# A change to a kernel

A Trainium2 kernel in raw Bass. Each change is traced through the code before it is run; then its result is given, and at the end why.

## The inputs

From the reference program:

~~~python
D_MODEL = 1024
BATCH = 1
SEQ = 128
DEPTH = 2
DEC_BATCH = 1
DEC_SEQ = 512
PAST_LEN = 128
GRID_W = 64
H_A = 4
Q_RANK = 192
KV_RANK = 128
NOPE_A = 64
ROPE_A = 32
V_A = 64
H_B = 4
P_B = 64
G_B = 2
N_B = 64
D_CONV = 5
SSD_CHUNK = 128
D_B = H_B * P_B
CONV_CH = D_B + 2 * G_B * N_B
H_C = 4
K_C = 64
V_C = 64
HGRN_CHUNK = 16
D_C = H_C * V_C
H_D = 4
KV_D = 2
G_D = H_D // KV_D
HD_D = 64
WINDOW = 128
ATTN_BLOCK = 128
ROPE_BASE = 10000.0
D_MIX = H_A * V_A + D_B + D_C + H_D * HD_D
D_FF = 2816
N_SUB = 3
ALPHA = (2 * DEPTH) ** 0.25
BETA = (8 * DEPTH) ** -0.25
EPS = 1e-6
F_MIN = 1e-6
IN_SIZES = (Q_RANK, KV_RANK, ROPE_A,
            D_B, CONV_CH, 2 * H_B,
            H_C * K_C, 2 * H_C * K_C, D_C, D_C,
            H_D * HD_D, KV_D * HD_D, KV_D * HD_D)
D_IN = sum(IN_SIZES)
IN_SPLITS = tuple(int(v) for v in np.cumsum(IN_SIZES)[:-1])
F32 = jnp.float32
NEG = -1e30
kernel_name = 'hybrid_diffusion_prefix_trunk_step'
~~~

The reference program's inputs, by name, type and shape:

~~~text
x_prompt: float32 [1, 128, 1024]
x_sample: float32 [1, 512, 1024]
cache_a_ckv: float32 [1, 2, 128, 128]
cache_a_krope: float32 [1, 2, 128, 32]
state_b_ssm: float32 [1, 2, 2, 4, 64, 64]
state_c_hgrn: float32 [1, 2, 2, 4, 64, 64]
cache_d_k: float32 [1, 2, 128, 2, 64]
cache_d_v: float32 [1, 2, 128, 2, 64]
c: float32 [1, 1024]
c_ctx: float32 [1024]
w_mod: float32 [2, 1024, 9216]
b_mod: float32 [2, 9216]
ln_g: float32 [2, 3, 1024]
ln_b: float32 [2, 3, 1024]
ffn_w_gu: float32 [2, 2, 1024, 5632]
ffn_w_down: float32 [2, 2, 2816, 1024]
w_in: float32 [2, 1024, 2920]
w_out: float32 [2, 1024, 1024]
mla_q_norm: float32 [2, 192]
mla_kv_norm: float32 [2, 128]
mla_w_uq: float32 [2, 192, 384]
mla_w_ukv: float32 [2, 128, 512]
ssd_conv_w: float32 [2, 5, 512]
ssd_conv_b: float32 [2, 512]
ssd_a_log: float32 [2, 2, 4]
ssd_dt_bias: float32 [2, 2, 4]
ssd_d: float32 [2, 2, 4]
ssd_norm: float32 [2, 256]
hgrn_lb_logits: float32 [2, 2, 256]
hgrn_norm: float32 [2, 256]
gqa_sink: float32 [2, 4]
~~~

## The kernel

This version passes the check below. Parts that the changes do not touch are left out, as marked.

~~~python
from contextlib import ExitStack
import itertools
import numpy as np
import concourse.bass as bass
from concourse import mybir
from concourse.alu_op_type import AluOpType as ALU
F32 = mybir.dt.float32
F32R = mybir.dt.float32r
I32 = mybir.dt.int32
ACT = mybir.ActivationFunctionType
AX_X = mybir.AxisListType.X
P = 128
D_MODEL, DEPTH, LAT, CTX, PAST = 1024, 2, 512, 128, 128
TOK = LAT + CTX
EXT = TOK + PAST
KT_M = D_MODEL // P
# ... lines 17 to 25 left out
H_A, NOPE, ROPE, V_A, Q_RANK, KV_RANK = 4, 64, 32, 64, 192, 128
QK_A = NOPE + ROPE
TAPS = 5
NCH = TOK // P
LEVELS = 7
# ... lines 31 to 46 left out
FIRST = {name: j for j, name in enumerate(FIRST_JOBS)}
# ... lines 48 to 52 left out
def constants():
# ... lines 54 to 63 left out
    def rope(dim):
# ... lines 65 to 68 left out
        for a, pos in enumerate((row, col)):
# ... lines 70 to 80 left out
    cos, sin, swap = rope(ROPE)
    ca, sa, pa = np.ones((QK_A, LAT)), np.zeros((QK_A, LAT)), np.zeros((QK_A, QK_A))
    ca[NOPE:], sa[NOPE:], pa[NOPE:, NOPE:] = cos, sin, swap
# ... lines 84 to 92 left out
    for lev in range(1, LEVELS + 1):
        m = 2 ** (lev - 1)
        same = i[:, None] // (2 * m) == i[None, :] // (2 * m)
        masks.append(same & (i[:, None] // m != i[None, :] // m))
    put("masks", np.concatenate([np.asarray(m, np.float32) for m in masks], 1))
    put("eps", np.full((P, 1), EPS))
    return np.concatenate(parts, 1).astype(np.float32), at
# ... lines 100 to 106 stand in the diff
    for kind in "AD":
        for t in (0, 1, 2, 3, None):
            for h in range(4):
                if t is None:
                    units.append(dict(kind=kind, h=h, q=LAT, lo=4, hi=5, cache=False, t=None, tiles=[4]))
# ... lines 112 to 115 left out
    return number, loaded, job, units
FIRST_MODS, RING_MODS, RING_AT = (0, 2, 1, 3, 4, 5), (10, 11, 13, 15), {0: 10, 2: 11, 4: 13, 6: 15}
# ... lines 118 to 126 left out
def mod_order():
# ... lines 128 to 132 left out
    return {x: n for n, x in enumerate(order)}
def per_layer(loaded, job):
    n = dict(par_load=16 * N_SMALL, pool_load=16, par_turned=1, par_ready=1, w_hi=2 * FFN_JOBS, w_lo=2 * FFN_JOBS,
             f_done=2 * FFN_JOBS, h_hi=16, h_lo=16, product=2 * FT, hid_hi=2 * FT, hid_lo=2 * FT, gated=2 * FT, modded=24,
             p_done=len(FIRST_JOBS), done=len(job), mean_ready=3, x_summed=3, settled=18, squared=24, sq_added=21, s_summed=3,
             delta_ready=3, delta_copied=3, dsq_ready=3, v_ready=3, var_ready=3, rstd=3, affine=24, normed=8, pads=1, conv_in=4, conv_out=4, conv_done=4, sm_out=1, xb_turned=NCH,
             xb_copied=NCH, dt_turned=1, dt_step=6, adt_ready=1, cum_done=1, ex_ready=1, skip_ready=1, ws_ready=1, s0_copied=1,
             rb_ready=2 * NCH, bz_ready=4, d_done=NCH, cb_done=NCH, e_done=NCH, cbm_done=NCH, sc_ready=2 * NCH, vd_ready=1, xs_ready=3,
             pv_ssd=NCH, y_added=NCH, st_done=1, st_used=1, st_ready=1, inter_done=4, inter_used=4, y_gated=1, y_sq=1, ms_ready=1,
             ssd_rstd=1, y_normed=1, y_turned=1, gla_act=1, level_k=1, att_done=24, att_used=24, exps=4 * LEVELS,
# ... lines 143 to 149 stand in the diff
    pairs = dict(freed=jobs, f_freed=[FFN_JOBS, FFN_JOBS], raw_loaded=[32 * FFN_JOBS, 32 * FFN_JOBS],
                 p_freed=[len(FIRST_JOBS[p::2]) for p in range(2)], w_used=[len(names) for names in SLOT_FILLS],
                 w_loaded=[per_slot[-1] for per_slot in loaded])
    return [{**{x: l * k for x, k in n.items()}, **{x: [l * k for k in ks] for x, ks in pairs.items()}} for l in range(DEPTH)]
def trunk_kernel(nc, a, consts, const_at):
    number, loaded_at, job, units = plan_layer()
    offsets, mod_at = per_layer(loaded_at, job), mod_order()
    with ExitStack() as ctx:
# ... lines 158 to 183 left out
        with ExitStack() as mixers:
# ... lines 185 to 188 left out
            MIX = mixed[:].rearrange("p (k t) -> p k t", k=KT_M)
            W = msb("w_slots", 2 * SLOT)[:].rearrange("p (s c) -> p s c", s=2)
            arena = msb("arena", ARENA)
# ... lines 192 to 211 left out
        for l in range(DEPTH):
            for pair in GATE_MODS.values():
                for n, i in enumerate(pair):
                    MOD_AT[l, i] = arena[:, (n + 1) * FG * TOK - SLOT:(n + 1) * FG * TOK]
            for pair in (ffn_mods(l, 0), norm_mods(l, 0), ffn_mods(l, 2), norm_mods(l, 2)):
                for n, x in enumerate(pair):
# ... lines 218 to 224 left out
        Q, KF, KB, PF, SE, SI, PB = (view(i * 1280, 2, TOK) for i in range(7))
# ... lines 226 to 233 left out
        Y, SQ, RB = SE, PB, view(15360, 2, TOK)
# ... lines 235 to 237 left out
        BZ = [arena[:, 8320:8320 + TOK], MIX[:, 7]]
# ... lines 239 to 251 left out
        SQA, CKN, CQN = view(0, 2, TOK), arena[:, TOK:TOK + EXT], view(TOK + EXT, 2, TOK)
        KVR, RA = RS[:], [MIX[:, 7], arena[:, 3 * TOK + EXT:4 * TOK + EXT]]
        KR = mixed[:, 0:EXT]
        CQ = [MIX[:, 6], KR[0:64, 0:TOK]]
        QA, KA = view(6656, 4, TOK), view(9216, 4, EXT)
# ... lines 257 to 260 left out
        QD, KD = view(17920, 2, TOK), arena[:, 19200:19200 + EXT]
        VD_LAT = view(19200 + EXT, 4, P)
        VD_CTX = NEWROWS[:, 2 * P + QK_A:3 * P + QK_A]
# ... lines 264 to 270 left out
        masks = cc("masks").bitcast(I32).rearrange("p (l n) -> p l n", l=LEVELS)
# ... lines 272 to 279 left out
        names = ("par_load pool_load par_turned par_ready "
                 "w_hi w_lo f_done h_hi h_lo product hid_hi hid_lo modded "
                 "done gated mean_ready x_summed settled squared sq_added s_summed delta_ready delta_copied dsq_ready v_ready var_ready rstd "
                 "affine normed p_done "
                 "pads conv_in conv_out conv_done sm_out xb_turned xb_copied dt_turned dt_step adt_ready cum_done ex_ready "
                 "skip_ready ws_ready s0_copied rb_ready bz_ready d_done cb_done e_done cbm_done sc_ready vd_ready xs_ready pv_ssd "
                 "y_added st_done st_used st_ready inter_done inter_used y_gated y_sq ms_ready ssd_rstd y_normed y_turned "
# ... lines 287 to 293 stand in the diff
        s = {n: sem(n) for n in names.split()}
        w_loaded = [sem("w_loaded_even"), sem("w_loaded_odd")]
        w_used = [sem("w_used_even"), sem("w_used_odd")]
        freed = [sem("freed_even"), sem("freed_odd")]
        p_freed = [sem("p_freed_even"), sem("p_freed_odd")]
# ... lines 299 to 308 left out
            def link(ins):
                count[0] += 1
                ins.then_inc(signal, 1)
                eng.wait_ge(signal, count[0])
# ... lines 313 to 316 left out
        def bc(ap, shape):
            return ap.broadcast_to(shape)
        rotated = [(KR[0:QK_A, 0:LAT], QK_A)] + [(QD[:, i, 0:LAT], P) for i in range(2)] + [(KD[:, 0:LAT], P)]
        rotated += [(QA[0:QK_A, h, 0:LAT], QK_A) for h in range(4)]
        blockctx = ctx.enter_context(nc.Block())
        @blockctx.sync
        def _(sp):
# ... lines 324 to 355 left out
            def load_params(l):
# ... lines 357 to 380 left out
                sp.dma_start(CKT[:, P + NOPE:P + QK_A], a["cache_a_krope"][0, l]).then_inc(small, 16)
# ... lines 382 to 384 left out
            for l in range(DEPTH):
# ... lines 386 to 394 left out
                def fill_ffn(sub):
                    w_dn = a["ffn_w_down"][l, sub // 2].rearrange("(k p) c -> p k c", p=P)
                    mods = [*ffn_mods(l, sub), *norm_mods(l, sub)]
                    for g in range(2):
# ... lines 399 to 416 left out
                        for m in range(KT_M):
# ... lines 418 to 420 left out
                            for k0, k1 in ((0, 6), (6, FG)):
                                sp.dma_start(dst[:, k0:k1], w_dn[:, g * FG + k0:g * FG + k1, m * P:(m + 1) * P])\
                                    .then_inc(raw_loaded[n % 2], 16)
                            if g == 1 and mods:
# ... lines 425 to 427 left out
                                elif m == 3:
                                    fill_mod(*mods[1])
                                elif m == 6:
                                    sp.wait_ge(mod_row, mod_at[mods[0]] + 1)
                                    fill_mod(*mods[2])
                                elif m == 7:
# ... lines 434 to 440 left out
                fill("bcs", [(w[:, :, 0:256], w_in[:, :, C_BC:C_BC + 256]), (w[:, :, 256:320], w_in[:, :, P:Q_RANK]),
                             (w[:, :, 320:352], w_in[:, :, C_KR:C_KR + ROPE]), (w[:, :, 352:360], w_in[:, :, C_DT:C_DT + 8])])
# ... lines 443 to 458 left out
                sp.wait_ge(s["mixed_ready"], o["mixed_ready"] + 2)
# ... lines 460 to 472 left out
                sp.wait_ge(s["new_ready"], o["new_ready"] + 1)
# ... lines 474 to 476 left out
                sp.dma_start(a["out_krope"][0, l], NEWROWS[:, 2 * P + NOPE:2 * P + QK_A]).then_inc(s["small_store"], 16)
# ... lines 478 to 493 left out
        def _(pe):
# ... lines 495 to 538 left out
            for l in range(DEPTH):
                o = offsets[l]
                def slot_free(j):
                    if j >= 2:
                        pe.wait_ge(freed[j % 2], o["freed"][j % 2] + j // 2)
# ... lines 544 to 546 left out
                def product(out, pairs):
                    for i, (lhs, rhs) in enumerate(pairs):
                        ins = mm(out, lhs, rhs, start=i == 0, stop=i == len(pairs) - 1)
                    return ins
                def dense(name, w, c0, m, src, kt, last=False):
                    j = job[name]
# ... lines 553 to 557 left out
                def used(at):
                    pe.wait_ge(s["done"], o["done"] + dense_count[0])
                    pe.sem_inc(w_used[at], 1)
# ... lines 561 to 576 left out
                def side_used(name):
                    pe.wait_ge(s["side_done"], o["side_done"] + SIDE.index(name) + 1)
                    pe.sem_inc(w_used[0], 1)
# ... lines 580 to 586 left out
                def first_rows(name, w, c0, chunks):
                    j = FIRST[name]
                    pe.wait_ge(p_freed[j % 2], o["p_freed"][j % 2] + j // 2)
                    for i, c in enumerate(chunks):
# ... lines 591 to 593 left out
                def first_used(name, at):
                    pe.wait_ge(s["p_done"], o["p_done"] + FIRST[name] + 1)
                    pe.sem_inc(w_used[at], 1)
                dense_count = [0]
                def run(name, *args):
                    dense(name, *args)
                    dense_count[0] = job[name] + 1
# ... lines 601 to 604 left out
                def ffn(sub):
                    def split_product(b0, par, c0, width, hi, lo, kt, last_hidden=0):
# ... lines 607 to 611 left out
                        for i, (hf, k) in enumerate(order):
# ... lines 613 to 729 left out
                def turn_xb():
                    pe.wait_ge(s["conv_done"], o["conv_done"] + 3)
                    for c in range(NCH):
# ... lines 733 to 735 left out
                        for i, src in enumerate((XT[:, 0, cols], XT[:, 1, cols], BB[:, cols])):
                            ins = nc.tensor.transpose(banks[:, 6 + c % 2, i * P:(i + 1) * P], src, ident)
                        ins.then_inc(s["xb_turned"], 1)
                def turn_dt():
                    pe.wait_ge(s["sm_out"], o["sm_out"] + 1)
                    for c in range(NCH):
                        ins = nc.tensor.transpose(banks[:, 4 + c // 4, (c % 4) * P:(c % 4) * P + N_SM], KR[0:N_SM, c * P:(c + 1) * P],
# ... lines 743 to 790 left out
                def carried(c):
# ... lines 792 to 794 left out
                    elif c == 1:
# ... lines 796 to 857 left out
                pe.wait_ge(s["mixed_ready"], o["mixed_ready"] + 1)
# ... lines 859 to 861 left out
                for lev in range(LEVELS + 1):
                    if lev == 0:
                        pe.wait_ge(s["level_k"], o["level_k"] + 1)
                    else:
                        pe.wait_ge(s["prods"], o["prods"] + 3 * lev)
                    q, k = (QL[lev % 2] if lev else Q), KL[lev % 2]
                    for c in range(NCH):
                        pair = c // 2
                        if lev and c % 2 == 0:
                            pe.wait_ge(s["att_used"], o["att_used"] + 3 * lev - 2 + pair)
# ... lines 872 to 878 left out
                    for name in SIDE_AT[lev]:
# ... lines 880 to 882 left out
                        if name[1]:
                            for x in sorted(RING_AT):
                                if x < lev:
                                    pe.wait_ge(mod_done, mod_at[l, RING_AT[x]] + 1)
# ... lines 887 to 889 left out
                    if lev in RING_AT:
                        i = RING_AT[lev]
                        weights(f"mod{i}")
                        pe.wait_ge(s["side_freed"], o["side_freed"] + max(SIDE.index(x) for r in SIDE_AT[0:lev + 1] for x in r if x[1]) + 1)
                        mod_rows(l, i, 7)
# ... lines 895 to 909 stand in the diff
                    for d in range(4):
                        c = 4 if t == 3 else (t, 3 - t)[d // 2]
                        ct = d % 2
                        ins = mm(banks[:, 4 + t % 2, d * P:(d + 1) * P], KTOK[:, c, d, :], V[:, c, ct * P:(ct + 1) * P], start=True, stop=True)
# ... lines 914 to 916 left out
                j = job["msq"]
                pe.wait_ge(s["aq_sq"], o["aq_sq"] + 2)
# ... lines 919 to 929 left out
                j = job["mskv"]
                pe.wait_ge(s["cs_used"], o["cs_used"] + 4)
                pe.wait_ge(s["aq_sq"], o["aq_sq"] + 3)
                for b, t0, n in SEGS:
# ... lines 934 to 939 stand in the diff
                    for c in range(NCH):
                        out = banks[:, b0 + ct, c * P:(c + 1) * P] if c < 4 else banks[:, b0 + 2, ct * P:(ct + 1) * P]
                        for hh in range(2):
                            h = 2 * ct + hh
                            ins = mm(out[64 * hh:64 * hh + 64], V[:, c, h * 64:(h + 1) * 64], ATT[c // 2][:, hh, c % 2, ct, :],
                                     start=True, stop=c == 4, skip_group_check=True)
                        if c < 4:
                            cols = slice(c * P, (c + 1) * P)
                            mm(out, SIN[:, c, ct, :], PF[:, ct, cols], start=False, stop=False, skip_group_check=True)
                            ins = mm(out, SIN[:, c, 2 + ct, :], SI[:, ct, cols], start=False, stop=True, skip_group_check=True)
                ins.then_inc(s["done"], 1)
                pe.wait_ge(s["side_freed"], o["side_freed"] + len(SIDE))
                pe.wait_ge(s["akv_norm"], o["akv_norm"] + 1)
                nc.tensor.transpose(banks[:, 7, 0:P], CKT[:, 0:P], ident)
                nc.tensor.transpose(banks[0:QK_A, 7, P:2 * P], CKT[:, P:P + QK_A], ident)
                nc.tensor.transpose(banks[:, 7, 2 * P:3 * P], CKT[:, 2 * P:3 * P], ident).then_inc(s["cache_turned"], 1)
                pe.wait_ge(s["aq_norm"], o["aq_norm"] + 2)
                def group_squares():
                    pe.wait_ge(s["ysq"], o["ysq"] + 1)
                    j = job["ms1"]
# ... lines 960 to 964 left out
                def rotate(n):
                    ap, rows = rotated[n]
                    if n >= 1:
                        pe.wait_ge(s["rot_used"], o["rot_used"] + n)
                    if n >= 4:
                        j = job[f"q{n - 4}"]
                        pe.wait_ge(freed[j % 2], o["freed"][j % 2] + j // 2 + 1)
                    mm(banks[0:rows, 6, :], (cc("swap_a", QK_A) if rows == QK_A else cc("swap_d")), ap, start=True, stop=True).then_inc(s["rot_done"], 1)
                for h in range(4):
                    j = job[f"q{h}"]
                    slot_free(j)
                    cols = slice(h * QK_A, (h + 1) * QK_A)
                    for b, t0, n in SEGS:
                        out = banks[0:QK_A, slot(j) + b, 0:n]
                        mm(out, W_UQ[:, 0, cols], CQN[:, 0, t0:t0 + n], start=True, stop=False)
                        ins = mm(out, W_UQ[0:64, 1, cols], CQN[0:64, 1, t0:t0 + n], start=False, stop=True)
                    ins.then_inc(s["done"], 1)
                    rotate(h)
# ... lines 983 to 996 stand in the diff
                for c in range(6):
                    out = banks[:, slot(j) + c // 2, (c % 2) * 256:(c % 2) * 256 + 256]
# ... lines 999 to 1005 stand in the diff
                def score(u):
                    un = units[u]
                    sl = 2 * (u % 2)
# ... lines 1009 to 1014 stand in the diff
                        rows = slice(64 * (un["h"] // 2), 64 * (un["h"] // 2) + 64)
                        q = QD[rows, un["h"] % 2, un["q"]:un["q"] + P]
                        key = KD[rows, :]
                    n = (un["hi"] - un["lo"]) * P
                    flat = banks[:, sl:sl + 2, :].rearrange("p b n -> p (b n)")
                    if un["cache"]:
                        ins = mm(flat[:, n:n + P], q, key[:, TOK:EXT], start=True, stop=True)
                    masked = []
                    if un["kind"] == "D" and un["cache"]:
                        if un["t"] > 0:
                            masked.append((0, ident, cc("far_before")))
                        if un["t"] < 3:
                            masked.append((n - P, cc("far_before"), ident))
                    ins = mm(flat[:, 0:n], q, key[:, un["lo"] * P:un["hi"] * P], start=True, stop=not masked, skip_group_check=True)
# ... lines 1029 to 1037 stand in the diff
                def values(u):
                    g = u // 4
                    pe.wait_ge(s["p_copied"], o["p_copied"] + u + 2)
                    if u % 4 == 0 and g >= 2:
                        pe.wait_ge(s["on_used"], o["on_used"] + g - 1)
                    tiles = units[u]["tiles"]
                    for i, t in enumerate(tiles):
                        for x in (u, u + 1):
                            h = units[x]["h"]
                            v = VA[:, t, h * 64:(h + 1) * 64] if units[x]["kind"] == "A" else VD[t][:, (h // 2) * 64:(h // 2) * 64 + 64]
                            rows = slice(64 * (h % 2), 64 * (h % 2) + 64)
                            ins = mm(banks[rows, 6 + g % 2, (h // 2) * P:(h // 2 + 1) * P], v, PTS[:, x % 4, i * P:(i + 1) * P],
                                     start=i == 0, stop=i == len(tiles) - 1, skip_group_check=True, tile_position=(0, 64 * (h % 2)))
# ... lines 1051 to 1056 stand in the diff
                    pe.wait_ge(s["scaled"], o["scaled"] + u + 1)
                    if u >= 1:
                        pe.wait_ge(s["p_copied"], o["p_copied"] + u)
                    pt = banks[:, 4:6, :].rearrange("p b n -> p (b n)")
                    for i in range(len(units[u]["tiles"])):
# ... lines 1062 to 1067 left out
                for m in range(KT_M):
                    if m % 4 == 0:
                        weights(f"o{m // 4}")
                    run(f"o{m}", w_slot(f"o{m // 4}", 8, 512), (m % 4) * P, P, MIX, 8)
# ... lines 1072 to 1075 left out
                pe.wait_ge(freed[job["o6"] % 2], o["freed"][job["o6"] % 2] + job["o6"] // 2 + 1)
# ... lines 1077 to 1087 left out
        def scale_of(un):
            return float((QK_A if un["kind"] == "A" else 64) ** -0.5)
# ... lines 1090 to 1097 left out
        def _(act):
            def f(out, in_, func=ACT.Copy, **kw):
                return nc.scalar.activation(out, in_, func, **kw)
# ... lines 1101 to 1113 left out
            for l in range(DEPTH):
# ... lines 1115 to 1118 left out
                def evacuate(name, dsts, func=ACT.Copy, rows=P, **kw):
                    j = job[name]
# ... lines 1121 to 1123 left out
                    ins.then_inc(freed[j % 2], 1)
                def both(name, dst, rows=P):
                    j = job[name]
# ... lines 1127 to 1132 left out
                def modulate(sub):
                    MOD = MODS[l]
                    for m in range(KT_M):
# ... lines 1136 to 1145 left out
                        for g, (b, t0, n) in enumerate(SEGS):
# ... lines 1147 to 1243 left out
                for i, name in enumerate(FIRST_JOBS[0:4]):
# ... lines 1245 to 1250 left out
                    act.sem_inc(p_freed[i % 2], 1)
# ... lines 1252 to 1254 left out
                for b, t0, n in HALVES:
                    ins = f(KR[0:N_SM, t0:t0 + n], p_cols("sm", b, N_SM))
                finish(ins, "sm_out", 1)
                act.sem_inc(p_freed[FIRST["sm"] % 2], 1)
# ... lines 1259 to 1270 left out
                def forget(i):
                    name = f"f{i}"
                    first_ready(name)
                    for b, t0, n in HALVES:
                        f((PF, SI)[i // 2][:, i % 2, t0:t0 + n], p_cols(name, b), ACT.Sigmoid)
                        ins = f((KF, KB)[i // 2][:, i % 2, t0:t0 + n], p_cols(name, b), ACT.Sigmoid, scale=-1.0)
                    finish(ins, "f_raw", i + 1)
                    act.sem_inc(p_freed[FIRST[name] % 2], 1)
# ... lines 1279 to 1293 left out
                first_out("hq0", Q[:, 0])
                first_out("hq1", Q[:, 1])
# ... lines 1296 to 1298 left out
                link(f(PF, PF, ACT.Ln))
                link(f(SI, SI, ACT.Ln))
# ... lines 1301 to 1307 left out
                first_out("g0", MIX[:, 4], ACT.Silu)
                first_out("g1", MIX[:, 5], ACT.Silu)
                act.wait_ge(s["y_turned"], o["y_turned"] + 1)
                for ct in range(2):
                    norm = PT2[:, R_SN + ct:R_SN + ct + 1]
                    f(MIX[:, 2 + ct, 0:LAT], banks[:, 6 + ct, :], scale=norm)
                    ins = f(MIX[:, 2 + ct, LAT:TOK], banks[:, 4, ct * P:(ct + 1) * P], scale=norm)
                finish(ins, "mixed_ready", 1)
                act.sem_inc(s["gla_act"], 1)
# ... lines 1317 to 1325 left out
                def round_out(lev):
                    for name in SIDE_AT[lev]:
                        side_out(name)
                    if lev in RING_AT:
                        mod_copy(l, RING_AT[lev], 7)
                side_to = dict(cq0=CQ[0], ckv=KVR, qd0=QD[:, 0], qd1=QD[:, 1], kd=KD)
                act.wait_ge(s["excl_zero"], o["excl_zero"] + 1)
                for lev in range(1, LEVELS + 1):
                    m = 2 ** (lev - 1)
                    if lev > 1:
                        act.wait_ge(s["att_done"], o["att_done"] + 3 * (lev - 1))
                        act.wait_ge(s["sums"], o["sums"] + 4 * (lev - 1))
                    (q1, q2), (k1, k2) = halves(QL[lev % 2], m), halves(KL[lev % 2], m)
                    for dst, src in ((q1, halves(SI, m)[0]), (q2, halves(PF, m)[1]),
                                     (k1, halves(SE, m)[0]), (k2, halves(PB, m)[1])):
                        f(dst, src, ACT.Exp).then_inc(s["exps"], 1)
                    if lev >= 2:
                        round_out(lev - 2)
                act.wait_ge(s["sums"], o["sums"] + 4 * LEVELS)
# ... lines 1345 to 1357 stand in the diff
                    j = job[name]
                    act.wait_ge(s["done"], o["done"] + j + 1)
                    if n == 0:
                        f(SQA[:, 0], KVR, ACT.Square).then_inc(s["aq_sq"], 1)
                    for b, t0, k in SEGS:
                        link(f(RA[n][:, t0:t0 + k], group_cols(j, b, k), ACT.Ln, scale=1.0 / size, bias=eps))
                    act.sem_inc(freed[j % 2], 1)
                    finish(f(RA[n], RA[n], ACT.Exp, scale=-0.5), "aq_rstd", n + 1)
# ... lines 1366 to 1368 left out
                f(SQ, Y, ACT.Square).then_inc(s["ysq"], 1)
                evacuate("q0", both("q0", QA[0:QK_A, 0], QK_A))
                j = job["ms1"]
# ... lines 1372 to 1375 left out
                act.sem_inc(freed[j % 2], 1)
                f(RB, RB, ACT.Exp, scale=-0.5).then_inc(s["y_rstd"], 1)
                act.wait_ge(s["cache_turned"], o["cache_turned"] + 1)
                link(f(CKN[:, TOK:EXT], banks[:, 7, 0:P]))
                link(f(KR[0:QK_A, TOK:EXT], banks[0:QK_A, 7, P:2 * P]))
# ... lines 1381 to 1400 stand in the diff
                    sc = SM[:, u // 4 % 2, :, un["h"]]
                    act.wait_ge(s["maxed"], o["maxed"] + u + 1)
                    if u >= 4:
                        act.wait_ge(s["p_turned"], o["p_turned"] + u - 3)
# ... lines 1405 to 1410 left out
                for u, un in enumerate(units):
# ... lines 1412 to 1429 left out
        def _(dve):
            v = nc.vector
            link = chain(dve, s["dve_chain"])
            def mod_add(l, i, bank, first=0):
                n = mod_at[l, i]
                dve.wait_ge(mod_turned, n + 1)
                at = (n % 2) * P + first
                src = banks[:, bank, at:at + P].rearrange("p (m g) -> p m g", g=N_TURN)[:, :, 0:2]
                sub, w, m0 = i // 6, i // 2 % 3, 4 * (i % 2)
                dst, bias = MODS[l][:, sub, w, m0:m0 + 4], bc(PTS1[l][:, 4 * i:4 * i + 4].unsqueeze(2), [P, 4, 2])
                if w == 1:
                    v.scalar_tensor_tensor(out=dst, in0=src, scalar=1.0, in1=bias, op0=ALU.add, op1=ALU.add).then_inc(mod_done, 1)
                elif w == 2 and sub != 1:
                    v.scalar_tensor_tensor(out=dst, in0=src, scalar=0.5, in1=bias, op0=ALU.mult, op1=ALU.add).then_inc(mod_done, 1)
                else:
                    v.tensor_tensor(dst, src, bias, ALU.add).then_inc(mod_done, 1)
# ... lines 1446 to 1448 left out
            v.tensor_tensor(LBT[:, 0:8].rearrange("p (l c) -> p l c", l=2), LBT[:, 0:8].rearrange("p (l c) -> p l c", l=2),
                            bc(LBW.unsqueeze(1), [P, 2, 4]), ALU.subtract).then_inc(init_lb, 1)
# ... lines 1451 to 1455 left out
            dve.sem_inc(par1_ready, 1)
# ... lines 1457 to 1461 left out
            for i in FIRST_MODS[0:4]:
                mod_add(0, i, 7)
# ... lines 1464 to 1471 left out
            for l in range(DEPTH):
# ... lines 1473 to 1493 left out
                def centre(i):
                    for b, t0, n in SEGS:
                        x2 = X[:, 2 * i:2 * i + 2, t0:t0 + n]
                        ins = v.scalar_tensor_tensor(out=x2, in0=bc(banks[:, 6 + b // 2, 0:n].unsqueeze(1), [P, 2, n]),
# ... lines 1498 to 1502 left out
                def settle(sub, m):
# ... lines 1504 to 1519 left out
                    if m > 4:
                        dve.sem_inc(s["settled"], 1)
# ... lines 1522 to 1527 left out
                def residual(name, sub, m):
                    j = job[name]
                    dve.wait_ge(mod_done, mod_at[l, 11] + 1)
                    dve.wait_ge(s["done"], o["done"] + j + 1)
                    for g, (b, t0, n) in enumerate(SEGS):
                        ins = v.scalar_tensor_tensor(out=X[:, m, t0:t0 + n], in0=group_cols(j, b, n), scalar=MOD[:, sub, 2, m, g:g + 1],
                                                     in1=X[:, m, t0:t0 + n], op0=ALU.mult, op1=ALU.add)
                    ins.then_inc(freed[j % 2], 1)
                    dve.wait_ge(freed[j % 2], o["freed"][j % 2] + j // 2 + 1)
                    settle(sub, m)
                def ffn(sub):
                    def hidden(par, c, hid, hi, lo, split_next):
# ... lines 1540 to 1543 left out
                        dve.sem_inc(f_freed[par], 1)
# ... lines 1545 to 1547 left out
                    for g in range(2):
# ... lines 1549 to 1551 left out
                        if g == 0:
                            for c in range(2):
                                hidden(c, c, h0 + c, hi2[:, 0:1, c, :], lo2[:, 0:1, c, :], lambda: weights_lo(n0 + c + 2))
                                if c == 0:
                                    for i in GATE_MODS[sub]:
                                        mod_add(l, i, 3)
# ... lines 1558 to 1564 left out
                        for m in range(KT_M):
# ... lines 1566 to 1577 left out
                            if g == 1:
# ... lines 1579 to 1583 left out
                                if mods and m in (4, 6):
                                    mod_add(*mods[m // 5], 3)
                def layer_norm(sub, meanwhile=None):
# ... lines 1587 to 1591 left out
                    def shift(i):
                        x2 = X[:, 2 * i:2 * i + 2, :]
                        link(v.tensor_tensor(x2, x2, bc(DELTA.unsqueeze(1), [P, 2, TOK]), ALU.subtract))
# ... lines 1595 to 1601 left out
                    if mods:
                        mod_add(*mods[0], 3)
# ... lines 1604 to 1609 left out
                    for m in range(KT_M):
# ... lines 1611 to 1614 left out
                        if m == 1 and mods:
                            mod_add(*mods[1], 3)
# ... lines 1617 to 1656 left out
                for d in range(2):
                    cols = slice(N_DT + 4 * d, N_DT + 4 * d + 4)
                    bias = DTP[:, 4 * d:4 * d + 4]
                    v.tensor_tensor(DTR[:, d, 0:4], dt_rows[:, :, cols], bc(bias.unsqueeze(1), [P, 4, 4]), ALU.add)
# ... lines 1661 to 1672 left out
                for d in range(2):
                    ins = v.tensor_tensor(ADT[:, d], DT[:, d], bc(step[:, d].unsqueeze(1), [P, 5, 4]), ALU.mult)
                finish(ins, "adt_ready", 1)
                def weighted(dst, src, w):
                    return v.tensor_tensor(dst.rearrange("p c (h n) -> p (c h) n", h=4), src.rearrange("p c (h n) -> p (c h) n", h=4),
                                           bc(w.rearrange("p c h -> p (c h)").unsqueeze(2), [P, 20, 64]), ALU.mult)
                def steps(c):
                    if c >= 2:
                        dve.wait_ge(s["sc_ready"], o["sc_ready"] + 2 * c - 2)
                    for d in range(2):
                        v.tensor_tensor(STEP[:, c % 2, d].rearrange("p (h n) -> p h n", h=4), bc(upto[:, d].unsqueeze(1), [P, 4, P]),
                                        bc(ADT[:, d, c].unsqueeze(2), [P, 4, P]), ALU.mult).then_inc(s["rb_ready"], 1)
                def scores(c):
# ... lines 1686 to 1688 left out
                    finish(v.tensor_tensor(masked, bc(banks[:, 6 + c % 2, 0:256].rearrange("p (g n) -> p g n", g=2).unsqueeze(1), [P, 2, 2, P]),
                                           bc(upto.unsqueeze(2), [P, 2, 2, P]), ALU.mult), "cbm_done", c + 1)
# ... lines 1691 to 1694 left out
                    for d in range(2):
                        v.tensor_tensor(SCORE[:, c % 2, d].rearrange("p (g h n) -> p g h n", g=2, h=2), decay,
                                        bc(masked[:, d].unsqueeze(2), [P, 2, 2, P]), ALU.mult).then_inc(s["sc_ready"], 1)
# ... lines 1698 to 1701 left out
                def gates(i):
# ... lines 1703 to 1705 left out
                    fg, key = (PF, SI)[d][:, ct], (KF, KB)[d][:, ct]
# ... lines 1707 to 1751 left out
                dve.sem_inc(s["st_ready"], 1)
                for c in range(4):
                    dve.wait_ge(s["inter_done"], o["inter_done"] + c + 1)
                    grown = STEP[:, c % 2, 0]
                    for d in range(2):
                        ins = v.tensor_tensor(grown[:, d * 256:(d + 1) * 256].rearrange("p (g h n) -> p g h n", g=2, h=2),
                                              banks[:, 4 + 2 * (c % 2):6 + 2 * (c % 2), d * P:(d + 1) * P].rearrange("p g (h n) -> p g h n", h=2),
                                              bc(DECAY_IN[:, d, c].rearrange("p (g h) -> p g h", g=2).unsqueeze(3), [P, 2, 2, 64]), ALU.mult)
# ... lines 1760 to 1767 left out
                finish(v.tensor_tensor(ys, ys, bc(YRSTD.unsqueeze(2), [P, 20, 64]), ALU.mult), "y_normed", 1)
                for p in range(2):
                    dve.wait_ge(p_freed[p], o["p_freed"][p] + len(FIRST_JOBS[p::2]))
                finish(v.tensor_tensor(KL[0], KF, KB, ALU.add), "level_k", 1)
                def merge(lev):
                    mask = (masks[:, lev - 1, :] if lev else eye).unsqueeze(1)
                    for pair in range(3):
                        n = 8 if pair < 2 else 4
                        dve.wait_ge(s["att_done"], o["att_done"] + 3 * lev + pair + 1)
                        att = ATT[pair].rearrange("p a c b n -> p (a c b) n")
                        both = banks[:, 2 * pair:2 * pair + 2, :]
                        src = both.rearrange("p a (m n) -> p (a m) n", n=P) if pair < 2 else both[:, :, 0:256].rearrange("p a (m n) -> p a m n", n=P)
                        if pair < 2:
                            ins = v.copy_predicated(att, bc(mask, [P, 8, P]), src)
                        else:
                            ins = v.copy_predicated(att.rearrange("p (a m) n -> p a m n", a=2), bc(mask.unsqueeze(1), [P, 2, 2, P]), src)
                        ins.then_inc(s["att_used"], 1)
                for lev in range(1, LEVELS + 1):
                    m = 2 ** (lev - 1)
                    wide = [P, 2 * TOK // (2 * m), m]
                    dve.wait_ge(s["exps"], o["exps"] + 4 * lev)
                    (p1, p2), (i1, i2), (e1, _), (_, b2) = (halves(x, m) for x in (PF, SI, SE, PB))
                    for i, (dst, add) in enumerate(((e1, p2[:, :, m - 1:m]), (b2, i1[:, :, 0:1]), (p2, p1[:, :, m - 1:m]), (i1, i2[:, :, 0:1]))):
                        if i >= 2:
                            dve.wait_ge(s["sums"], o["sums"] + 4 * (lev - 1) + i - 1)
                        v.tensor_tensor(dst, dst, bc(add, wide), ALU.add).then_inc(s["sums"], 1)
                    merge(lev - 1)
                    ql = QL[lev % 2]
                    v.tensor_tensor(ql, ql, Q, ALU.mult).then_inc(s["prods"], 1)
# ... lines 1797 to 1818 stand in the diff
                    for hh in range(2):
                        rows = slice(64 * hh, 64 * hh + 64)
                        if t == 3:
                            link(v.tensor_copy(FIN[rows, :].rearrange("p (d n) -> p d n", d=4), cs[rows, :, rows]))
                            continue
# ... lines 1824 to 1828 left out
                    dve.sem_inc(s["cs_used"], 1)
                dve.sem_inc(s["fin_out"], 1)
                dve.sem_inc(s["sin_ready"], 1)
                dve.wait_ge(s["aq_rstd"], o["aq_rstd"] + 1)
                for ct, rows in ((0, P), (1, 64)):
                    v.scalar_tensor_tensor(out=CQN[0:rows, ct], in0=CQ[ct], scalar=PT2[0:rows, R_QN + ct:R_QN + ct + 1],
                                           in1=RA[0][0:rows], op0=ALU.mult, op1=ALU.mult).then_inc(s["aq_norm"], 1)
                dve.wait_ge(s["aq_rstd"], o["aq_rstd"] + 2)
                v.scalar_tensor_tensor(out=CKN[:, 0:TOK], in0=KVR, scalar=PT2[:, R_KVN:R_KVN + 1], in1=RA[1],
                                       op0=ALU.mult, op1=ALU.mult).then_inc(s["akv_norm"], 1)
                j = job["y1"]
# ... lines 1840 to 1842 left out
                for src, cols in parts:
                    link(v.tensor_copy(Y[:, :, cols], src))
                dve.sem_inc(freed[j % 2], 1)
                dve.sem_inc(s["y_ready"], 1)
                for n, (ap, rows) in enumerate(rotated):
                    cos, sin = (cc("cos_a", QK_A), cc("sin_a", QK_A)) if rows == QK_A else (cc("cos_d"), cc("sin_d"))
                    dve.wait_ge(s["rot_done"], o["rot_done"] + n + 1)
# ... lines 1850 to 1862 stand in the diff
                    n = len(un["tiles"]) * P
                    src = banks[:, 2 * (u % 2):2 * (u % 2) + 2, :].rearrange("p b n -> p (b n)")[:, 0:n]
                    dve.wait_ge(s["scored"], o["scored"] + u + 1)
                    link(v.reduce_max(sc[:, 0:1], src, AX_X))
                    if un["kind"] == "A":
# ... lines 1868 to 1885 left out
                for u in range(len(units) + 2):
# ... lines 1887 to 1890 left out
                    if u >= 4 and u % 4 == 1:
# ... lines 1892 to 1895 left out
                        v.tensor_copy(MIX[:, tile:tile + 2, un["q"]:un["q"] + P],
# ... lines 1897 to 1909 left out
        def _(pool):
            g = nc.gpsimd
            g.memset(CKT[:, P:P + NOPE], 0.0).then_inc(init_ready, 1)
# ... lines 1913 to 1915 left out
            for l in range(DEPTH):
# ... lines 1917 to 1920 left out
                pool.sem_inc(s["pads"], 1)
# ... lines 1922 to 1930 left out
                g.tensor_tensor(YS.rearrange("p c (h n) -> p c h n", h=4), XTOK.rearrange("p c (h n) -> p c h n", h=4),
                                bc(DS[:].unsqueeze(1).unsqueeze(3), [P, 5, 4, 64]), ALU.mult).then_inc(s["xs_ready"], 1)
                pool.wait_ge(s["ws_ready"], o["ws_ready"] + 1)
                for d in range(2):
                    g.tensor_tensor(XST[d].rearrange("p c (h n) -> p (c h) n", h=4), XTOK.rearrange("p c (h n) -> p (c h) n", h=4),
                                    bc(DT_OUT[:, d].rearrange("p c h -> p (c h)").unsqueeze(2), [P, 20, 64]), ALU.mult).then_inc(s["xs_ready"], 1)
                pool.wait_ge(s["y_turned"], o["y_turned"] + 1)
                link(g.memset(SE, 0.0))
                link(g.memset(PB, 0.0))
                pool.sem_inc(s["excl_zero"], 1)
                pool.wait_ge(s["att_done"], o["att_done"] + 3 * LEVELS)
                link(g.memset(SIN, 0.0))
                pool.sem_inc(s["sin_zero"], 1)
# ... lines 1944 to 1947 left out
_OUTS = [("y_p", (1, CTX, D_MODEL)), ("y_s", (1, LAT, D_MODEL)), ("out_ckv", (1, DEPTH, CTX, KV_RANK)),
         ("out_krope", (1, DEPTH, CTX, ROPE)), ("out_b", (1, DEPTH, 2, 4, 64, 64)), ("out_c", (1, DEPTH, 2, 4, 64, 64)),
# ... lines 1950 to 1966 left out
~~~

## The check

Each version is built for the chip and then run in the instruction-level simulator with its race detector on. The run must end, and the outputs must be finite and agree with the reference within bounds. A version can fail by a data race, a semaphore race, a deadlock, NaN or inf, wrong values, a read of memory that it has not written, or a refusal by the build. The simulator fills memory that was never written with NaN and refuses most reads of bytes that still belong to an earlier tile.

## Change 1, to the kernel above

~~~diff
--- before.py
+++ after.py
@@ -100,7 +100,7 @@
 def plan_layer():
     loaded = [list(itertools.accumulate(16 * FILL_DMAS.get(name, 1) for name in names)) for names in SLOT_FILLS]
     number = {name: (s, n) for s, names in enumerate(SLOT_FILLS) for n, name in enumerate(names)}
-    jobs = ["msq", "mskv", "y1", "q0", "ms1"] + [f"q{h}" for h in range(1, 4)] + [f"k{h}" for h in range(4)] + ["va"]
+    jobs = ["msq", "mskv", "y1", "q0", "ms1"] + [f"q{h}" for h in range(1, 4)] + ["k0", "k1", "k2", "va", "k3"]
     jobs += [f"o{m}" for m in range(KT_M)]
     job = {n: i for i, n in enumerate(jobs)}
     units = []
@@ -143,7 +143,7 @@
              prods=3 * LEVELS, sums=4 * LEVELS, fin_exp=4, fin_prod=4, k_turned=5, k_copied=5, cs_done=4, cs_used=4, sin_zero=1,
              sin_ready=1, fin_out=2, ft_turned=1, ft_ready=1, y_ready=1, ysq=1, y_rstd=1,
              excl_zero=1, f_raw=4, f_ready=4, mixed_ready=2, aq_sq=3, aq_rstd=2, aq_norm=2,
-             akv_norm=1, cache_turned=1, cache_ready=1, rot_done=8, rot_used=8, roped=8, kcopied=2, attn_in_act=1,
+             akv_norm=1, cache_turned=1, cache_ready=1, rot_done=8, rot_used=8, roped=8, kcopied=2,
              new_turned=1, new_ready=1, scored=40, maxed=40, expd=40, p_turned=40, p_copied=40, pv_done=20, scaled=40,
              on_used=10, side_done=len(SIDE), side_freed=len(SIDE), state_store=96, small_store=64)
     jobs = [len([j for j in job.values() if j % 2 == p]) for p in range(2)]
@@ -287,7 +287,7 @@
                  "level_k gla_act att_done att_used exps prods sums fin_exp fin_prod k_turned k_copied "
                  "cs_done cs_used sin_zero sin_ready fin_out ft_turned ft_ready "
                  "y_ready ysq y_rstd excl_zero f_raw f_ready mixed_ready "
-                 "aq_sq aq_rstd aq_norm akv_norm cache_turned cache_ready rot_done rot_used roped kcopied attn_in_act "
+                 "aq_sq aq_rstd aq_norm akv_norm cache_turned cache_ready rot_done rot_used roped kcopied "
                  "new_turned new_ready scored maxed expd p_turned p_copied pv_done scaled on_used "
                  "side_done side_freed "
                  "state_store small_store act_chain dve_chain pool_chain")
@@ -895,15 +895,17 @@
                         pe.wait_ge(mod_row, mod_at[l, i] + 1)
                         pe.sem_inc(w_used[1], 1)
                         mod_turn(l, i, 7, 2 * P)
-                pe.wait_ge(s["fin_prod"], o["fin_prod"] + 4)
-                pe.wait_ge(s["att_used"], o["att_used"] + 3 * (LEVELS + 1))
+                pe.wait_ge(s["fin_prod"], o["fin_prod"] + 2)
                 for c in range(NCH):
+                    if c in (0, 2):
+                        pe.wait_ge(s["att_used"], o["att_used"] + 3 * LEVELS + c // 2 + 1)
                     if c >= 4:
                         pe.wait_ge(s["k_copied"], o["k_copied"] + c - 3)
                     for d in range(4):
                         ins = nc.tensor.transpose(banks[:, c % 4, d * P:(d + 1) * P], (KF, KB)[d // 2][:, d % 2, c * P:(c + 1) * P], ident)
                     ins.then_inc(s["k_turned"], 1)
                 pe.wait_ge(s["k_copied"], o["k_copied"] + NCH)
+                pe.wait_ge(s["att_used"], o["att_used"] + 3 * (LEVELS + 1))
                 def chunk_state(t):
                     if t >= 2:
                         pe.wait_ge(s["cs_used"], o["cs_used"] + t - 1)
@@ -934,6 +936,7 @@
                     ins = mm(banks[:, slot(j) + b, 0:n], ones, SQA[:, 0, t0:t0 + n], start=True, stop=True)
                 ins.then_inc(s["done"], 1)
                 pe.wait_ge(s["sin_ready"], o["sin_ready"] + 1)
+                pe.wait_ge(s["fin_prod"], o["fin_prod"] + 4)
                 b0 = slot(job["y1"])
                 slot_free(job["y1"])
                 for ct in range(2):
@@ -983,14 +986,15 @@
                     if h == 0:
                         group_squares()
                 pe.wait_ge(s["cache_ready"], o["cache_ready"] + 1)
-                for h in range(4):
+                def keys(h):
                     j = job[f"k{h}"]
                     slot_free(j)
                     wk = W_UKV[:, h * P:h * P + NOPE]
                     mm(banks[0:NOPE, slot(j), :], wk, CKN[:, 0:LAT], start=True, stop=True)
                     mm(banks[0:NOPE, slot(j) + 2, 0:256], wk, CKN[:, LAT:EXT], start=True, stop=True).then_inc(s["done"], 1)
-                    if h < 3:
-                        rotate(4 + h)
+                for h in range(3):
+                    keys(h)
+                    rotate(4 + h)
                 j = job["va"]
                 slot_free(j)
                 wv = W_UKV.rearrange("p (h w c) -> p h w c", h=4, w=2)[:, :, 1, :]
@@ -999,7 +1003,8 @@
                     ins = mm(out, CKN[:, c * P:(c + 1) * P], wv, start=True, stop=True)
                 ins.then_inc(s["done"], 1)
                 rotate(7)
-                pe.wait_ge(s["attn_in_act"], o["attn_in_act"] + 1)
+                keys(3)
+                pe.wait_ge(s["roped"], o["roped"] + 4)
                 nc.tensor.transpose(banks[:, 7, 0:P], CKN[:, LAT:TOK], ident)
                 nc.tensor.transpose(banks[:, 7, P:2 * P], KD[:, LAT:TOK], ident)
                 nc.tensor.transpose(banks[:, 7, 2 * P:2 * P + QK_A], KR[0:QK_A, LAT:TOK], ident[0:QK_A, 0:QK_A]).then_inc(s["new_turned"], 1)
@@ -1009,6 +1014,8 @@
                     if u >= 2:
                         pe.wait_ge(s["expd"], o["expd"] + u - 1)
                     if un["kind"] == "A":
+                        if u < 4:
+                            pe.wait_ge(s["roped"], o["roped"] + 5 + u)
                         q = QA[0:QK_A, un["h"], un["q"]:un["q"] + P]
                         key = KA[0:QK_A, un["h"], :]
                     else:
@@ -1029,9 +1036,7 @@
                     for i, (at, m1, m2) in enumerate(masked):
                         ins = mm(flat[:, at:at + P], m1, m2, start=False, stop=i == len(masked) - 1, skip_group_check=True)
                     ins.then_inc(s["scored"], 1)
-                pe.wait_ge(s["roped"], o["roped"] + 8)
                 pe.wait_ge(s["kcopied"], o["kcopied"] + 2)
-                pe.wait_ge(s["new_ready"], o["new_ready"] + 1)
                 pe.wait_ge(s["pool_load"], o["pool_load"] + 16)
                 for p in range(2):
                     pe.wait_ge(freed[p], o["freed"][p] + len([j for j in range(job["o0"]) if j % 2 == p]))
@@ -1051,6 +1056,7 @@
                     ins.then_inc(s["pv_done"], 1)
                 score(0)
                 score(1)
+                pe.wait_ge(s["new_ready"], o["new_ready"] + 1)
                 for u in range(len(units)):
                     if u + 2 < len(units):
                         score(u + 2)
@@ -1345,13 +1351,14 @@
                 ends = lambda ap, i: ap.rearrange("p k (c i) -> p k c i", i=P)[:, :, :, i]
                 link(f(DEC[:, 0], ends(PF, P - 1), ACT.Exp))
                 link(f(DEC[:, 1], ends(SI, 0), ACT.Exp))
-                for ap in (PF, SI, SE, PB):
+                for ap in (SE, PB, PF, SI):
                     f(ap, ap, ACT.Exp).then_inc(s["fin_exp"], 1)
                 round_out(LEVELS - 1)
                 round_out(LEVELS)
                 for c in range(NCH):
                     act.wait_ge(s["k_turned"], o["k_turned"] + c + 1)
                     f(KTOK[:, c], banks[:, c % 4, :].rearrange("p (d n) -> p d n", d=4)).then_inc(s["k_copied"], 1)
+                act.wait_ge(s["fin_prod"], o["fin_prod"] + 4)
                 f(SQA[:, 0], CQ[0], ACT.Square).then_inc(s["aq_sq"], 1)
                 f(SQA[0:64, 1], CQ[1], ACT.Square).then_inc(s["aq_sq"], 1)
                 for n, (name, size) in enumerate((("msq", Q_RANK), ("mskv", KV_RANK))):
@@ -1381,20 +1388,20 @@
                 finish(f(KD[:, TOK:EXT], banks[:, 7, 2 * P:3 * P]), "cache_ready", 1)
                 for h in range(1, 4):
                     evacuate(f"q{h}", both(f"q{h}", QA[0:QK_A, h], QK_A))
-                for h in range(4):
+                    if h < 3:
+                        act.wait_ge(s["roped"], o["roped"] + 1)
+                        f(KA[NOPE:QK_A, 2 * h - 2:2 * h, :], bc(KR[NOPE:QK_A, :].unsqueeze(1), [ROPE, 2, EXT])).then_inc(s["kcopied"], 1)
+                def keys_out(h):
                     b0 = slot(job[f"k{h}"])
                     evacuate(f"k{h}", [(banks[0:NOPE, b0, :], KA[0:NOPE, h, 0:LAT]), (banks[0:NOPE, b0 + 2, 0:256], KA[0:NOPE, h, LAT:EXT])])
+                for h in range(3):
+                    keys_out(h)
                 b0 = slot(job["va"])
                 pair = lambda ap: ap.rearrange("p (c n) -> p c n", n=256)
                 evacuate("va", [(pair(banks[:, b0 + i, :]), VA[:, 2 * i:2 * i + 2, :]) for i in range(3)])
-                for p in range(2):
-                    act.wait_ge(freed[p], o["freed"][p] + len([j for j in range(job["va"] + 1) if j % 2 == p]))
-                act.sem_inc(s["attn_in_act"], 1)
+                keys_out(3)
                 act.wait_ge(s["new_turned"], o["new_turned"] + 1)
                 finish(f(NEWROWS[:, 0:2 * P + QK_A], banks[:, 7, 0:2 * P + QK_A]), "new_ready", 1)
-                act.wait_ge(s["roped"], o["roped"] + 1)
-                for i in range(2):
-                    f(KA[NOPE:QK_A, 2 * i:2 * i + 2, :], bc(KR[NOPE:QK_A, :].unsqueeze(1), [ROPE, 2, EXT])).then_inc(s["kcopied"], 1)
                 def probs(u):
                     un = units[u]
                     n = len(un["tiles"]) * P
@@ -1797,22 +1804,25 @@
                     (k1, k2) = halves(KL[lev % 2], m)
                     v.tensor_tensor(k1, k1, halves(KF, m)[0], ALU.mult).then_inc(s["prods"], 1)
                     v.tensor_tensor(k2, k2, halves(KB, m)[1], ALU.mult).then_inc(s["prods"], 1)
+                    if lev == LEVELS:
+                        dve.wait_ge(s["prods"], o["prods"] + 3 * LEVELS)
+                        for i, (x, y) in enumerate(((KF, SE), (KB, PB))):
+                            dve.wait_ge(s["fin_exp"], o["fin_exp"] + i + 1)
+                            v.tensor_tensor(x, x, y, ALU.mult).then_inc(s["fin_prod"], 1)
                     if lev - 1 in RING_AT:
                         mod_add(l, RING_AT[lev - 1], 7, 2 * P)
-                merge(LEVELS)
-                dve.wait_ge(s["fin_exp"], o["fin_exp"] + 4)
-                for x, y in ((PF, Q), (SI, Q)):
-                    v.tensor_tensor(x, x, y, ALU.mult).then_inc(s["fin_prod"], 1)
-                for x, y in ((KF, SE), (KB, PB)):
-                    v.tensor_tensor(x, x, y, ALU.mult).then_inc(s["fin_prod"], 1)
-                if LEVELS in RING_AT:
-                    mod_add(l, RING_AT[LEVELS], 7, 2 * P)
                 dve.wait_ge(s["sin_zero"], o["sin_zero"] + 1)
                 src = S0C[:].rearrange("p (d n) -> p d n", d=4)
                 for d in range(2):
                     for hh in range(2):
                         rows = slice(64 * hh, 64 * hh + 64)
                         link(v.tensor_copy(SIN[rows, 3 * d, 2 * d:2 * d + 2, rows], src[rows, 2 * d:2 * d + 2, :]))
+                merge(LEVELS)
+                dve.wait_ge(s["fin_exp"], o["fin_exp"] + 4)
+                for x, y in ((PF, Q), (SI, Q)):
+                    v.tensor_tensor(x, x, y, ALU.mult).then_inc(s["fin_prod"], 1)
+                if LEVELS in RING_AT:
+                    mod_add(l, RING_AT[LEVELS], 7, 2 * P)
                 for t in range(4):
                     dve.wait_ge(s["cs_done"], o["cs_done"] + t + 1)
                     cs = banks[:, 4 + t % 2, :].rearrange("p (d n) -> p d n", d=4)
@@ -1850,13 +1860,15 @@
                     finish(v.tensor_tensor(ROT[0:rows], banks[0:rows, 6, :], sin, ALU.mult), "rot_used", n + 1)
                     link(v.tensor_tensor(ap, ap, cos, ALU.mult))
                     finish(v.tensor_tensor(ap, ap, ROT[0:rows], ALU.add), "roped", n + 1)
-                    if n == 0:
+                    if n == 1:
                         dve.wait_ge(s["y_rstd"], o["y_rstd"] + 1)
                         for ct in range(2):
                             link(v.scalar_tensor_tensor(out=Y[:, ct], in0=Y[:, ct], scalar=PT2[:, R_HN + ct:R_HN + ct + 1], in1=RB[:, ct],
                                                         op0=ALU.mult, op1=ALU.mult))
-                        link(v.tensor_tensor(MIX[:, 4:6], Y, MIX[:, 4:6], ALU.mult))
-                        dve.sem_inc(s["mixed_ready"], 1)
+                    elif n in (2, 3):
+                        link(v.tensor_tensor(MIX[:, n + 2], Y[:, n - 2], MIX[:, n + 2], ALU.mult))
+                        if n == 3:
+                            dve.sem_inc(s["mixed_ready"], 1)
                 def row_max(u):
                     un = units[u]
                     sc = SM[:, u // 4 % 2, :, un["h"]]
~~~

### Trace

1. Hunks, in order.
   - `plan_layer`: `va` becomes job 11 and `k3` job 12.
   - `per_layer` and the names: `attn_in_act` goes.
   - PE: key transposes wait `fin_prod`+2, with `att_used` waits per bank pair; `fin_prod`+4 moves to just before `y1`.
   - PE: `keys(h)` becomes a function; `va` and `rotate(7)` precede `keys(3)`; `roped`+4 precedes the bank 7 transposes; `score` gains `roped` waits; `new_ready` moves after `score(1)`.
   - ACT: final exps go SE, PB, PF, SI; a `fin_prod`+4 wait precedes SQA; the KA rope copies move after q1 and q2; k3 is evacuated after va.
   - DVE: the KF and KB products move into level 7; the SIN seed copies move before `merge(7)`; the Y gating spreads over n = 1, 2, 3.

2. Job numbers: msq 0, mskv 1, y1 2, q0 3, ms1 4, q1 5, q2 6, q3 7, k0 8, k1 9, k2 10, va 11, k3 12, o0 13. PE issues `done` in exactly that order: keys 0 to 2, va, then `keys(3)`. ACT evacuates k0, k1, k2, va, k3. For k3, `slot_free(12)` asks `freed[0]` >= 6, which is jobs 0, 2, 4, 6, 8, 10. For va, `freed[1]` >= 5 is jobs 1, 3, 5, 7, 9. Seven even and six odd jobs still precede o0, so the parity totals hold. A use of `job["va"]` as "last job" on a left-out line cannot be seen; the printed one, in the removed `attn_in_act` block, is gone.

3. Does the new `fin_exp` wait in level 7 cycle? ACT does its final exps after `sums`+28. DVE makes sums 25 to 28 early in level 7, before `merge(6)` and the products. ACT's level-7 exps need `att_done` 18 and `sums` 24. Its `round_out(5)` needs PE level 5, whose late ring additions (`RING_AT` 0, 2, 4) DVE has already made by level 5. PE level 7 needs `prods` 21, incremented before the DVE wait, and `att_used` up to 21, which is `merge(6)`. Ring 6 runs after: ACT copies mod 15 in `round_out(6)` after all four exps, and DVE adds it after fin_prod 2. No cycle.

4. Data of these products: `dve.wait_ge(s["prods"], o["prods"] + 3 * LEVELS)` lets the KL products finish reading KF and KB before they are overwritten. SE is exponentiated first (fin_exp 1), PB second, matching i + 1. ACT's own level-7 reads of SE and PB come earlier: DVE waits for them (`exps`) before it makes the `sums` that ACT waits for ahead of its final exps. So fin_prod 1, 2 mean KF, KB and 3, 4 mean PF, SI. PE's `fin_prod`+2 before transposing KF and KB names the right ones.

5. PSUM in the transposes. c=0 waits `att_used` 22: pair 0, banks 0 and 1, has been read. c=1 writes bank 1. c=2 waits 23: banks 2 and 3. c=4 reuses bank 0 after `k_copied` 1. Pair 2 reads banks 4 and 5, and `chunk_state` writes those only after `att_used` 24. The Trainium skill's PSUM page says engines collide only on the same bank and quadrant; DVE in 4 and 5 beside PE and ACT in 0 to 3 is disjoint.

6. Does an early KTOK copy hit something DVE still uses? Formerly fin_prod 4 and att_used 24 preceded it. Now DVE may still be in `merge(7)` or PF*Q, SI*Q. KTOK's address is left out. It must coexist with ATT, SIN, PF and SI until `y1`, and it cannot lie on KF or KB. Q is the only newly exposed short-lived operand: columns 0 to 1279, while KTOK takes 5*4*128 = 2560 columns and KF follows Q. An unbroken KTOK cannot sit there. SQA does lie on Q, and the added ACT wait on `fin_prod`+4 closes that write.

7. PF and SI are read by `y1`; `fin_prod`+4 precedes it. ATT is covered by the 24 wait. The SIN copies still follow `sin_zero`, which Pool raises after `att_done` 21; PE reaches that before it needs `merge(7)`, so DVE waiting there first does not block. The copies write only bytes the memset has already claimed.

8. KA rope rows. h=1 writes heads 0:2, h=2 writes 2:4: all four. KR columns TOK:EXT are written by a linked ACT copy before; columns 0:LAT come by `roped`+1. rotate(0) is issued after q0 and needs nothing from q1 onward, so ACT's wait ends. KA spans 9216 to 12287; Y is 5120 to 6399, SQ 7680 to 8959, RB 15360 to 16639. Tiles read by earlier matmuls are released because q1's `done` follows `y1` on PE, whose matmuls complete in program order by the skill's TensorE page. The NOPE rows are other partitions of KA.

9. Y gating. n=1 waits `y_rstd`, which needs `ms1`; PE issues `group_squares` inside h=0, before q1 and rotate(1). DVE can reach n=1 because rotate(1) needs only `rot_used` 1. The two scalings are linked, then n=2 multiplies MIX[:,4] by Y[:,0] and n=3 MIX[:,5] by Y[:,1], with `mixed_ready` raised once. Later ACT writes: QA starts at 6656 and KA ends at 12287, both clear of Y and RB. VA's address is left out, but va follows rotate(6), which needs `rot_used` 6, after all Y work.

10. Bank 7: the transposes follow `cache_ready`, whose ACT reads of bank 7 are finished by then. Their inputs are columns LAT:TOK, which rotation does not touch. `roped`+4 means n=3, issued long before, so no cycle with ACT, which waits `new_turned` after k3. Bank 7 is next used by `values` with g=1, inside the loop after `new_ready`. VD_CTX is another slice of NEWROWS, used there too.

11. Attention start. The first four units are kind A, t=0, h=0..3, so `roped`+5+u matches rotated[4+h]. u=3 implies 8, covering later A and D units. Scores use banks 0 to 3, after all 13 jobs are freed; `kcopied` 2 covers KA's rope rows and `freed` its NOPE rows. Bank 6 holds rotate(7)'s output: `values(0)` needs `p_copied`, which follows DVE's row maxima, later in DVE order than its read of bank 6. Removed `roped`+8 and `attn_in_act` are therefore replaced.

12. Forecast: no fault appears on the printed lines. The riskiest new access is the early transposing of KF and KB into banks that DVE is still merging; `pe.wait_ge(s["att_used"], o["att_used"] + 3 * LEVELS + c // 2 + 1)` closes it. What remains open is unseen aliasing and any unseen line that relied on va being last. A pass is expected.

Verdict before the run: it passes the check (chance of passing: 82 in 100).

### Result

The version passed the check. It also gave the right result on a Trainium2 chip.

## Why change 1 passed

A near version failed with a data race:

~~~text
RaceCondition: Single-core race (core 0)
WRITE(arena) without proper synchronization with prior op READ(arena) which is DVE instruction #423, but this WRITE is only synchronized with DVE instructions through #420.
Prior Instruction I-16641 : DVE TensorTensor out=[dt.float32@arena_set+6400:[[20480, 128], [1, 1280]]] in=[dt.float32@arena_set+6400:[[20480, 128], [1, 1280]], dt.float32@arena_set:[[20480, 128], [1, 1280]]] op=AluOpType.mult  update:S[fin_prod]++1
Current Instruction I-13958 : ACT Activation out=[dt.float32@arena_set:[[20480, 128], [1, 640]]] in=[dt.float32@mixed_set+3840:[[5120, 128], [1, 640]], 0, 1, 0] func=ActivationFunctionType.Square  update:S[aq_sq]++1
~~~

From that version to this one:

~~~diff
--- before.py
+++ after.py
@@ -1359,4 +1359,5 @@
                     act.wait_ge(s["k_turned"], o["k_turned"] + c + 1)
                     f(KTOK[:, c], banks[:, c % 4, :].rearrange("p (d n) -> p d n", d=4)).then_inc(s["k_copied"], 1)
+                act.wait_ge(s["fin_prod"], o["fin_prod"] + 4)
                 f(SQA[:, 0], CQ[0], ACT.Square).then_inc(s["aq_sq"], 1)
                 f(SQA[0:64, 1], CQ[1], ACT.Square).then_inc(s["aq_sq"], 1)
~~~

The place most easily broken is columns 0 to 1279 of `arena`. `Q` is `view(0, 2, TOK)` there, and `SQA` is declared on the same columns. The change moves `merge(LEVELS)` and the products `((PF, Q), (SI, Q))` late on DVE, while PE's key transposes now wait on `fin_prod` only up to + 2, which counts the KF and KB products, and on `att_used`, which counts merges. ACT's `k_turned` waits therefore no longer carry the Q products with them. In the kernel before the change, PE waited for `fin_prod` + 4 before the first transpose, so ACT inherited that order.

The near version lacked only `act.wait_ge(s["fin_prod"], o["fin_prod"] + 4)`. Its message names the pair: DVE #423 reads 1280 columns from `arena_set` and multiplies them into +6400, which is `SI`, and ACT's Square of `CQ[0]` writes columns 0 to 639. ACT was ordered only through #420. With the wait, all four products finish before either `SQA` write. It cannot cycle, because the DVE products and the ring addition ahead of them need PE's `att_done` and `mod_turned`, ACT's `fin_exp` and Pool's `sin_zero`, all raised without the squares.

The deciding rule comes from the code and the message: an overwrite by another engine must be ordered after the last read, here by a wait that counts that read.

The trace in hindsight. The forecast was right. Step 6 decided it: it placed `SQA` on `Q` and named ACT's added `fin_prod` + 4 wait as what closes the write. Step 12 ranked the `att_used` wait as riskiest instead, but the near run shows only the `SQA` overwrite failing. Step 6 argued KTOK's place by elimination, its address being left out, and step 9 argued VA's by job order. The pass settles for the simulator the doubts about KTOK, VA and any unseen line that relied on `va` being last; the correct chip result agrees with it.

To carry over. When a wait on a producer count is lowered or moved later on one engine, find the other engines that inherited the old order through it, and check that the writes to each buffer laid over an operand of the delayed instructions are still ordered after their last count, by their own wait or through another engine's.
